# A change to a kernel

A Trainium2 kernel in Tile for eight cores. Each change is traced through the code before it is run; then its result is given, and at the end why.

## The inputs

From the reference program:

~~~python
D_MODEL = 1024
BATCH = 1
SEQ = 256
DEPTH = 1
CHUNK = 64
Q_BLOCK = 128
MIX_WIDTH = D_MODEL
FOX_HEAD_DIM = 64
FOX_WIDTH = MIX_WIDTH // 2
FOX_HEADS = FOX_WIDTH // FOX_HEAD_DIM
GLA_HEADS = 4
GLA_VAL_WIDTH = MIX_WIDTH - FOX_WIDTH
GLA_VAL_DIM = GLA_VAL_WIDTH // GLA_HEADS
GLA_KEY_WIDTH = GLA_VAL_WIDTH // 2
GLA_KEY_DIM = GLA_KEY_WIDTH // GLA_HEADS
GLA_GATE_RANK = 16
GLA_GATE_TAU = 16.0
N_EXPERTS = 32
TOP_K = 4
D_FF = D_MODEL
SWIGLU_LIMIT = 7.0
SWIGLU_ALPHA = 1.702
EPS = 1e-5
PROJ_SPLITS = (FOX_WIDTH, FOX_WIDTH, FOX_WIDTH, FOX_HEADS,
               GLA_KEY_WIDTH, GLA_KEY_WIDTH, GLA_VAL_WIDTH, GLA_GATE_RANK, GLA_VAL_WIDTH)
PROJ_WIDTH = sum(PROJ_SPLITS)
kernel_name = "hybrid_fox_gla_moe_block"
_drawn_inputs = setup_float32
def setup_float32(seed: int = 0) -> dict:
    key = jax.random.key(0)
    ks = jax.random.split(key, 20)
    f32 = jnp.float32
    nrm = lambda k, shape, s: jax.random.normal(k, shape, f32) * s
    return {
        "x": jax.random.normal(ks[0], (BATCH, SEQ, D_MODEL), f32),
        "norm1_g": 1.0 + nrm(ks[1], (DEPTH, D_MODEL), 0.02),
        "w_in": nrm(ks[2], (DEPTH, D_MODEL, PROJ_WIDTH), D_MODEL ** -0.5),
        "fox_f_bias": jnp.linspace(1.0, 5.0, FOX_HEADS, dtype=f32)[None] + nrm(ks[3], (DEPTH, FOX_HEADS), 0.1),
        "gla_gate_up": nrm(ks[4], (DEPTH, GLA_GATE_RANK, GLA_KEY_WIDTH), GLA_GATE_RANK ** -0.5),
        "gla_gate_bias": nrm(ks[5], (DEPTH, GLA_KEY_WIDTH), 0.1),
        "gla_norm_g": 1.0 + nrm(ks[6], (DEPTH, GLA_VAL_DIM), 0.02),
        "w_out": nrm(ks[7], (DEPTH, MIX_WIDTH, D_MODEL), MIX_WIDTH ** -0.5),
        "norm2_g": 1.0 + nrm(ks[8], (DEPTH, D_MODEL), 0.02),
        "router_w": nrm(ks[9], (DEPTH, D_MODEL, N_EXPERTS), D_MODEL ** -0.5),
        "router_b": nrm(ks[10], (DEPTH, N_EXPERTS), 0.01),
        "exp_w_in": nrm(ks[11], (DEPTH, N_EXPERTS, D_MODEL, 2 * D_FF), D_MODEL ** -0.5),
        "exp_b_in": nrm(ks[12], (DEPTH, N_EXPERTS, 2 * D_FF), 0.02),
        "exp_w_out": nrm(ks[13], (DEPTH, N_EXPERTS, D_FF, D_MODEL), D_FF ** -0.5),
        "exp_b_out": nrm(ks[14], (DEPTH, N_EXPERTS, D_MODEL), 0.02),
        "final_g": 1.0 + nrm(ks[15], (D_MODEL,), 0.02),
    }
def setup_float32(seed=0):
    import zlib
    import numpy as np
    out = dict(_drawn_inputs(seed))
    spreads = {}
    factors = {'exp_b_in': 5.509, 'exp_b_out': 6.386, 'final_g': 2.861}
    for name, (base, spread) in spreads.items():
        noise = np.random.default_rng([zlib.crc32(name.encode()), seed]).standard_normal(out[name].shape)
        drawn = base * np.exp(spread * noise) if base else spread * noise
        out[name] = __import__('jax').numpy.asarray(drawn.astype(out[name].dtype))
    for name, factor in factors.items():
        out[name] = (out[name] * factor).astype(out[name].dtype)
    return out
def setup_inputs():
    return {k: jnp.asarray(v).astype(jnp.bfloat16) for k, v in setup_float32(0).items()}
~~~

## The kernel

This version passes the check below.

~~~python
from contextlib import ExitStack
import concourse.bass as bass
from concourse import mybir
ALL = ("core_a", "core_b", "hbm")
BF = mybir.dt.bfloat16
F32 = mybir.dt.float32
HF = mybir.dt.float16
OP = mybir.AluOpType
AF = mybir.ActivationFunctionType
AX = mybir.AxisListType
RG = [list(range(8))]
EPS = 1e-5
CAP = 64
NEG = -1.0e30
DEPTH = 3
A2A = "R (S p) (g f) -> S (p g) R f"
AGP = "R (p g) f -> S (R p) (g f)"
PG = dict(p=16, g=8)
def input_shard_spec():
    return {
        "exp_w_in": (None, ALL, None, None),
        "exp_b_in": (None, ALL, None),
        "exp_w_out": (None, ALL, None, None),
        "exp_b_out": (None, ALL, None),
    }
def kernel(tc, ins, outs):
    nc = tc.nc
    V, A, G, PE, SP = nc.vector, nc.scalar, nc.gpsimd, nc.tensor, nc.sync
    ds = bass.ds
    out = outs[0]
    x = ins["x"]
    psp = SP.partition_id()
    pac = A.partition_id()
    pgp = G.partition_id()
    pdv = V.partition_id()
    def after(inst, prev, sync=False):
        cls = mybir.DependencyClass.Sync if sync else mybir.DependencyClass.NoSync
        tc.add_manual_dep(inst.ins, prev.ins.name,
                          mybir.DependencyInfo(cls, mybir.DependencyReason.DATA), reason="order")
    class Chain:
        def __init__(self):
            self.prev = None
        def __call__(self, inst):
            if self.prev is not None:
                after(inst, self.prev)
            self.prev = inst
            return inst
    peq, acq, dvq = Chain(), Chain(), Chain()
    with ExitStack() as stack:
        wp = stack.enter_context(tc.sbuf_pool(name="wring", bufs=1))
        sb = stack.enter_context(tc.sbuf_pool(name="keep", bufs=1))
        pp = stack.enter_context(tc.psum_pool(name="ps", bufs=8))
        mstack = ExitStack()
        mx = mstack.enter_context(tc.sbuf_pool(name="mix", bufs=1))
        def bank(dt=F32):
            return pp.tile([128, 512] if dt == F32 else [128, 1024], dt, tag="b", name="b")
        A.preload_act_table_set("natural_log_exp_and_others")
        X = [mx.tile([128, 1024], BF, name=f"X{a}") for a in range(2)]
        SP.dma_start(out=X[0][:], in_=x[0, 0:128, :])
        A.dma_start(out=X[1][:], in_=x[0, 128:256, :])
        wv = ins["w_in"][0].rearrange("(k p) c -> p k c", p=128)
        wqk = mx.tile([128, 8, 128], BF, name="wqk")
        wgt = mx.tile([128, 8, 80], BF, name="wgt")
        wn = mx.tile([128, 8, 321], BF, name="wn")
        def wload(eng, dst, off, n):
            eng.dma_start(out=dst, in_=wv[:, :, ds(off, n)])
        wload(SP, wgt[:, :, 0:64], (psp // 2) * 64 + 1544, 64)
        wload(A, wgt[:, :, 64:80], 2568, 16)
        wload(SP, wn[:, :, 64:128], (psp // 2) * 64 + 1800, 64)
        wload(A, wn[:, :, 320:321], pac + 1536, 1)
        wload(SP, wn[:, :, 128:192], psp * 64 + 2056, 64)
        wload(A, wn[:, :, 192:256], (pac + 1 - (pac % 2) * 2) * 64 + 2056, 64)
        wload(SP, wn[:, :, 0:64], psp * 64 + 1024, 64)
        wload(A, wn[:, :, 256:320], pac * 64 + 2584, 64)
        wload(SP, wqk[:, :, 0:64], psp * 64, 64)
        wload(A, wqk[:, :, 64:128], pac * 64 + 512, 64)
        wor = mx.tile([128, 1024], BF, name="wor")
        SP.dma_start(out=wor[0:64, :], in_=ins["w_out"][0, ds(psp * 64, 64), :])
        SP.dma_start(out=wor[64:128, :], in_=ins["w_out"][0, ds(psp * 64 + 512, 64), :])
        ident = sb.tile([128, 128], BF, name="ident")
        identf = sb.tile([128, 128], F32, name="identf")
        identh = sb.tile([128, 128], HF, name="identh")
        onesb = sb.tile([128, 128], BF, name="onesb")
        V.memset(onesb[:], 1.0)
        epst = sb.tile([128, 1], F32, name="epst")
        V.memset(epst[:], EPS)
        def sel(outap, inap, op, base, pattern, cm, fill=0.0):
            G.affine_select(out=outap, in_=inap, compare_op=op, fill=fill, base=base,
                            pattern=pattern, channel_multiplier=cm)
        sel(ident[:], onesb[:], OP.is_equal, 0, [[-1, 128]], 1)
        g1r = mx.tile([8, 128], BF, name="g1r")
        G.dma_start(out=g1r[:], in_=ins["norm1_g"][0].rearrange("(k p) -> k p", p=128))
        fb = mx.tile([128, 1], BF, name="fb")
        G.dma_start(out=fb[:], in_=ins["fox_f_bias"][0:1, ds(pgp, 1)].to_broadcast([128, 1]))
        up = mx.tile([32, 64], BF, name="up")
        G.dma_start(out=up[0:16, :], in_=ins["gla_gate_up"][0, :, ds((pgp // 2) * 64, 64)])
        G.dma_start(out=up[16:17, :], in_=ins["gla_gate_bias"][0:1, ds((pgp // 2) * 64, 64)])
        V.tensor_copy(identh[:], ident[:])
        V.tensor_copy(identf[:], ident[:])
        nuinc = mx.tile([128, 256], BF, name="nuinc")
        V.memset(nuinc[:], -1.0)
        sel(nuinc[:, 0:128], nuinc[:, 0:128], OP.is_ge, 0, [[1, 128]], -1)
        m1 = mx.tile([128, 128], BF, name="m1")
        sel(m1[:], onesb[:], OP.is_gt, 0, [[-1, 128]], 1)
        m0 = mx.tile([128, 128], BF, name="m0")
        h0 = mx.tile([128, 128], BF, name="h0")
        V.memset(m0[64:128, :], 0.0)
        V.memset(h0[64:128, :], 0.0)
        V.memset(h0[0:64, :], 1.0)
        V.tensor_copy(m0[0:64, :], m1[0:64, :])
        negm = mx.tile([128, 128], BF, name="negm")
        V.memset(negm[:], 0.0)
        sel(negm[:], negm[:], OP.is_ge, 0, [[-1, 128]], 1, fill=NEG)
        glT = mx.tile([32, 256], HF, name="glT")
        V.memset(glT[:], 1.0)
        ustr = sb.tile([128, 128], BF, name="ustr")
        sel(ustr[:], onesb[:], OP.is_gt, 0, [[1, 128]], -1)
        iot = sb.tile([128, CAP], F32, name="iot")
        G.iota(iot[:], pattern=[[1, CAP]], base=1, channel_multiplier=0, allow_small_or_imprecise_dtypes=True)
        blk = sb.tile([128, 128], F32, name="blk")
        V.memset(blk[:], 1.0)
        bv = blk[:].rearrange("q (p g) -> q p g", g=8)
        sel(bv, bv, OP.is_ge, 0, [[-8, 16], [0, 8]], 1)
        sel(bv, bv, OP.is_ge, 7, [[8, 16], [0, 8]], -1)
        selb = sb.tile([128, 4, CAP], BF, name="selb")
        V.memset(selb[:], 1.0)
        sel(selb[:], selb[:], OP.is_equal, 0, [[-1, 4], [0, CAP]], 1)
        bi = sb.tile([128, 2048], BF, name="bi")
        V.memset(bi[:], 0.0)
        bo = sb.tile([128, 1024], BF, name="bo")
        V.memset(bo[:], 0.0)
        cT = sb.tile([128, 2, 128], HF, name="cT")
        V.memset(cT[:], 0.0)
        ng = mx.tile([128, 64], BF, name="ng")
        G.dma_start(out=ng[:], in_=ins["gla_norm_g"][0:1, ds((pgp % 2) * 64, 64)].to_broadcast([128, 64]))
        xo = sb.tile([128, 2, 2, 64], BF, name="xo")
        xov = x[0].rearrange("(a q) (c g f) -> a c q g f", a=2, c=2, f=64)
        for a in range(2):
            for c in range(2):
                G.dma_start(out=xo[:, a, c, :], in_=xov[a, c, ds(pgp * 16, 16), :, :])
        g2t = sb.tile([128, 2, 64], BF, name="g2t")
        gft = sb.tile([128, 2, 64], BF, name="gft")
        rw = sb.tile([128, 8, 32], BF, name="rw")
        rwv = ins["router_w"][0].rearrange("(c g f) e -> c f g e", c=2, f=64)
        for c in range(2):
            for t, nm_ in ((g2t, ins["norm2_g"][0]), (gft, ins["final_g"])):
                v_ = nm_.rearrange("(c g f) -> c g f", c=2, f=64)[c]
                G.dma_start(out=t[:, c, :], in_=v_.unsqueeze(0).to_broadcast([16, 8, 64]))
            G.dma_start(out=rw[c * 64:(c + 1) * 64, :, :], in_=rwv[c])
        rb = sb.tile([32, 32], BF, name="rb")
        G.dma_start(out=rb[:], in_=ins["router_b"][0:1, :].to_broadcast([32, 32]))
        G.dma_start(out=bi[0:4, :], in_=ins["exp_b_in"][0])
        G.dma_start(out=bo[0:4, :], in_=ins["exp_b_out"][0])
        ss = mx.tile([128, 2], F32, name="ss")
        sq = mx.tile([128, 1024], BF, name="sq")
        r1 = mx.tile([128, 2], F32, name="r1")
        xn = [mx.tile([128, 1024], HF, name=f"xn{a}") for a in range(2)]
        g1p = bank(BF)
        PE.transpose(g1p[:, 0:8], g1r[:], ident[0:8, 0:8])
        g1T = mx.tile([128, 8], F32, name="g1T")
        V.tensor_copy(g1T[:], g1p[:, 0:8])
        xT = mx.tile([128, 8, 256], HF, name="xT")
        for a in range(2):
            A.activation(sq[:], X[a][:], AF.Square, accum_out=ss[:, a:a + 1])
            A.activation(r1[:, a:a + 1], ss[:, a:a + 1], AF.Ln, scale=1.0 / 1024, bias=epst[:, 0:1])
            A.activation(r1[:, a:a + 1], r1[:, a:a + 1], AF.Exp, scale=-0.5)
            V.tensor_scalar(xn[a][:], X[a][:], r1[:, a:a + 1], None, OP.mult)
            tp = bank(HF)
            for k in range(8):
                PE.transpose(tp[:, k * 128:(k + 1) * 128], xn[a][:, k * 128:(k + 1) * 128], identh[:])
            if a == 0:
                V.tensor_tensor(xT[:, :, 0:128], tp[:].rearrange("p (k t) -> p k t", k=8),
                                g1T[:].unsqueeze(2).to_broadcast([128, 8, 128]), OP.mult)
            else:
                for k in range(8):
                    A.activation(xT[:, k, 128:256], tp[:, k * 128:(k + 1) * 128], AF.Copy, scale=g1T[:, k:k + 1])
        pgt = bank()
        for k in range(8):
            PE.matmul(pgt[0:80, 0:256], wgt[:, k, :], xT[:, k, :], start=(k == 0), stop=(k == 7))
        gqT = mx.tile([64, 256], HF, name="gqT")
        V.tensor_copy(glT[0:16, :], pgt[64:80, 0:256])
        A.activation(gqT[:], pgt[0:64, 0:256], AF.Copy, scale=0.125)
        vv = mx.tile([128, 2, 64], HF, name="vv")
        gk = mx.tile([128, 2, 64], F32, name="gk")
        gv = mx.tile([128, 2, 128], HF, name="gv")
        go = mx.tile([128, 2, 64], F32, name="go")
        Z = mx.tile([128, 2, 65], F32, name="Z")
        fbf = mx.tile([128, 1], F32, name="fbf")
        V.tensor_copy(fbf[:], fb[:])
        pz = bank()
        for a in range(2):
            PE.matmul(pz[:, a * 64:(a + 1) * 64], glT[0:17, a * 128:(a + 1) * 128], up[0:17, :], start=True, stop=True)
        V.tensor_copy(Z[:, :, 0:64], pz[:, 0:128].rearrange("p (a c) -> p a c", a=2))
        pns = []
        for a in range(2):
            pn = bank()
            for k in range(8):
                PE.matmul(pn[:, 0:321], xT[:, k, a * 128:(a + 1) * 128], wn[:, k, :], start=(k == 0), stop=(k == 7))
            V.tensor_scalar(Z[:, a, 64:65], pn[:, 320:321], fbf[:, 0:1], None, OP.add)
            pns.append(pn)
        az = mx.tile([128, 2, 65], F32, name="az")
        ls = mx.tile([128, 2, 65], HF, name="ls")
        V.scalar_tensor_tensor(az[:], Z[:], -1.0, Z[:], OP.mult, OP.max)
        A.activation(az[:], az[:], AF.Exp, scale=-1.0)
        A.activation(az[:], az[:], AF.Ln, bias=1.0)
        V.scalar_tensor_tensor(ls[:], Z[:], 0.0, az[:], OP.min, OP.subtract)
        for a in range(2):
            pn = pns[a]
            V.tensor_copy(gk[:, a, :], pn[:, 64:128])
            A.copy(gv[:, a, :], pn[:, 128:256])
            A.copy(vv[:, a, :], pn[:, 0:64])
            V.tensor_copy(go[:, a, :], pn[:, 256:320])
        pqk = bank()
        for k in range(8):
            PE.matmul(pqk[:, 0:256], wqk[:, k, :], xT[:, k, :], start=(k == 0), stop=(k == 7))
        qT = mx.tile([64, 256], HF, name="qT")
        kT = mx.tile([64, 256], HF, name="kT")
        A.activation(qT[:], pqk[0:64, 0:256], AF.Copy, scale=0.125)
        V.tensor_copy(kT[:], pqk[64:128, 0:256])
        pk = bank()
        pkv = pk[:, 0:384].rearrange("p (i c) -> p i c", i=6)
        PE.matmul(pkv[:, 0:3, :], m1[:], ls[:, 0:1, 0:64].to_broadcast([128, 3, 64]), start=True, stop=False, skip_group_check=True)
        PE.matmul(pkv[:, 4, :], m1[:], ls[:, 1, 0:64], start=False, stop=False, skip_group_check=True)
        PE.matmul(pkv[:, 3:6:2, :], m0[:], ls[:, :, 0:64], start=False, stop=False, skip_group_check=True)
        PE.matmul(pkv[:, 1, :], h0[:], ls[:, 1, 0:64], start=False, stop=False, skip_group_check=True)
        PE.matmul(pkv[:, 2, :], onesb[:], ls[:, 1, 0:64], start=False, stop=True, skip_group_check=True)
        ek = mx.tile([128, 6, 64], F32, name="ek")
        A.activation(ek[:], pkv, AF.Exp, scale=1.0 / 16)
        kd = mx.tile([128, 6, 64], HF, name="kd")
        V.tensor_tensor(kd[:, 0:4, :], ek[:, 0:4, :], gk[:, 0:1, :].to_broadcast([128, 4, 64]), OP.mult)
        V.tensor_tensor(kd[:, 4:6, :], ek[:, 4:6, :], gk[:, 1:2, :].to_broadcast([128, 2, 64]), OP.mult)
        pr_ = mx.tile([128, 2, 256], F32, name="pr_")
        pb = mx.tile([128, 2, 256], HF, name="pb")
        sm = mx.tile([128, 2], F32, name="sm")
        nm = mx.tile([128, 2], F32, name="nm")
        sc = []
        for a in range(2):
            n = 128 * (a + 1)
            s_ = bank()
            PE.matmul(s_[:, 0:n], ls[:, 0, 64:65].to_broadcast([128, 128]), nuinc[:, 0:n], start=True, stop=False, skip_group_check=True)
            if a == 1:
                PE.matmul(s_[:, 128:256], ls[:, 1, 64:65].to_broadcast([128, 128]), nuinc[:, 0:128], start=False, stop=False, skip_group_check=True)
            PE.matmul(s_[:, a * 128:n], ident[:], negm[:], start=False, stop=False, skip_group_check=True)
            sc.append(s_)
        for a in range(2):
            n = 128 * (a + 1)
            s_ = sc[a]
            PE.matmul(s_[:, 0:n], qT[:, a * 128:(a + 1) * 128], kT[:, 0:n], start=False, stop=True, skip_group_check=True)
            V.tensor_reduce(nm[:, a:a + 1], s_[:, 0:n], AX.X, OP.max, negate=True)
            A.activation(pr_[:, a, 0:n], s_[:, 0:n], AF.Exp, bias=nm[:, a:a + 1], accum_out=sm[:, a:a + 1])
            V.reciprocal(sm[:, a:a + 1], sm[:, a:a + 1])
            V.tensor_scalar(pb[:, a, 0:n], pr_[:, a, 0:n], sm[:, a:a + 1], None, OP.mult)
        pst = bank()
        psv = pst[0:64, :].rearrange("p (j v) -> p j v", j=4)
        PE.matmul(psv[:, 1, :], kd[:, 0, :], gv[:, 0, :], start=True, stop=False, skip_group_check=True)
        PE.matmul(psv[:, 2, :], kd[:, 1, :], gv[:, 0, :], start=False, stop=False, skip_group_check=True)
        PE.matmul(psv[:, 3, :], kd[:, 2, :], gv[:, 0, :], start=False, stop=False, skip_group_check=True)
        PE.matmul(psv[:, 3, :], kd[:, 4, :], gv[:, 1, :], start=False, stop=False, skip_group_check=True)
        PE.matmul(psv[:, 0, :], kd[0:64, 3, :], gv[0:64, 0, :], start=False, stop=False, skip_group_check=True)
        PE.matmul(psv[:, 2, :], kd[0:64, 5, :], gv[0:64, 1, :], start=False, stop=True, skip_group_check=True)
        stb = mx.tile([64, 4, 128], HF, name="stb")
        V.tensor_copy(stb[:, 0:2, :], psv[:, 0:2, :])
        A.copy(stb[:, 2:4, :], psv[:, 2:4, :])
        po = bank()
        for j in range(4):
            a, h = j // 2, j % 2
            PE.matmul(po[h * 64:h * 64 + 64, a * 128:(a + 1) * 128], gqT[:, j * 64:(j + 1) * 64], stb[:, j, :],
                      start=True, stop=True)
        eg = mx.tile([128, 2, 64], F32, name="eg")
        G.tensor_scalar(eg[:], go[:], -80.0, None, OP.max)
        A.activation(eg[:], eg[:], AF.Exp, scale=-1.0)
        G.tensor_scalar(eg[:], eg[:], 1.0, None, OP.add)
        V.reciprocal(eg[:], eg[:])
        G.tensor_tensor(eg[:], eg[:], go[:], OP.mult)
        G.tensor_tensor(eg[:], eg[:], ng[:].unsqueeze(1).to_broadcast([128, 2, 64]), OP.mult)
        ptp = bank(HF)
        PE.transpose(ptp[:, 0:128], pb[:, 0, 0:128], identh[:])
        PE.transpose(ptp[:, 128:256], pb[:, 1, 0:128], identh[:])
        PE.transpose(ptp[:, 256:384], pb[:, 1, 128:256], identh[:])
        pT = mx.tile([128, 384], HF, name="pT")
        V.tensor_copy(pT[:], ptp[:, 0:384])
        feat = mx.tile([128, 256], HF, name="feat")
        pf = bank()
        PE.matmul(pf[0:64, 0:256], vv[:, 0, :], pT[:, 0:256], start=True, stop=False, skip_group_check=True)
        PE.matmul(pf[0:64, 128:256], vv[:, 1, :], pT[:, 256:384], start=False, stop=True, skip_group_check=True)
        A.copy(feat[0:64, :], pf[0:64, 0:256])
        so = mx.tile([128, 2], F32, name="so")
        for a in range(2):
            A.activation(sq[:, 0:128], po[:, a * 128:(a + 1) * 128], AF.Square, accum_out=so[:, a:a + 1])
        A.activation(so[:], so[:], AF.Ln, scale=1.0 / 128, bias=epst[:, 0:1])
        A.activation(so[:], so[:], AF.Exp, scale=-0.5)
        gl = mx.tile([128, 2, 64], HF, name="gl")
        ptg = bank(HF)
        for a in range(2):
            V.scalar_tensor_tensor(gl[:, a, :], po[:, a * 128:a * 128 + 64], so[:, a:a + 1], eg[:, a, :], OP.mult, OP.mult)
            PE.transpose(ptg[0:64, a * 128:(a + 1) * 128], gl[:, a, :], identh[:])
        V.tensor_copy(feat[64:128, :], ptg[0:64, 0:256])
        part = [sb.tile([128, 2, 512], HF, name=f"part{c}", tag=f"part{c}") for c in range(2)]
        recv = [sb.tile([128, 8, 2, 64], HF, name=f"recv{c}") for c in range(2)]
        with tc.collective(replica_groups=RG, shared_outs=[recv[0][:], recv[1][:]], sems=2) as cc:
            inc = [0, 0]
            for c in range(2):
                for a in range(2):
                    pw = bank()
                    PE.matmul(pw[:], feat[:, a * 128:(a + 1) * 128], wor[:, c * 512:(c + 1) * 512], start=True, stop=True)
                    V.tensor_copy(part[c][:, a, 0:256], pw[:, 0:256])
                    A.copy(part[c][:, a, 256:512], pw[:, 256:512])
                    inc[c] += cc.remote_dma_broadcast_einops(recv[c][:, :, a, :], part[c][:, a, :], remote_sem=cc.sems[c],
                                                             rearrange=A2A, sizes=PG)
            for c in range(2):
                cc.wait_inc(cc.sems[c], inc[c], acquire=[recv[c][:]])
        mstack.close()
        eb = stack.enter_context(tc.sbuf_pool(name="exp", bufs=1, reuse_waits="tile"))
        sq2 = eb.tile([128, 128], BF, name="sq2")
        hh = sb.tile([128, 2, 2, 64], F32, name="hh")
        s2 = sb.tile([128, 2], F32, name="s2")
        r2 = sb.tile([128, 2], F32, name="r2")
        n2f = sb.tile([128, 2, 2, 64], F32, name="n2f")
        n2b = sb.tile([128, 2, 2, 64], HF, name="n2b")
        N2 = [sb.tile([128, 1024], HF, name=f"N2_{a}") for a in range(2)]
        cmb = sb.tile([32, 32], F32, name="cmb")
        N2c = sb.tile([128, 2, 32], F32, name="N2c")
        nTh = sb.tile([128, 2, 128], HF, name="nTh")
        nTl = sb.tile([128, 2, 128], HF, name="nTl")
        def sum8(rc, dst, add):
            ph = bank()
            for r in range(8):
                PE.matmul(ph[:, 0:128], ident[:], rc[:, r, :, :], start=(r == 0), stop=(r == 7))
            V.tensor_tensor(dst, ph[:, 0:128].rearrange("p (a f) -> p a f", a=2), add, OP.add)
        with tc.collective(replica_groups=RG, shared_outs=[N2[0][:], N2[1][:], N2c[:]], sems=2) as cc:
            for c in range(2):
                sum8(recv[c], hh[:, :, c, :], xo[:, :, c, :])
            for a in range(2):
                A.activation(sq2[:], hh[:, a, :, :], AF.Square, accum_out=s2[:, a:a + 1])
            pb_ = bank()
            PE.matmul(pb_[:, 0:2], blk[:], s2[:], start=True, stop=True)
            A.activation(r2[:], pb_[:, 0:2], AF.Ln, scale=1.0 / 1024, bias=epst[:, 0:1])
            A.activation(r2[:], r2[:], AF.Exp, scale=-0.5)
            inc1 = 0
            pnt = bank()
            for a in range(2):
                V.scalar_tensor_tensor(n2f[:, a, :, :], hh[:, a, :, :], r2[:, a:a + 1], g2t[:], OP.mult, OP.mult)
                A.copy(n2b[:, a, :, :], n2f[:, a, :, :])
                for c in range(2):
                    inc1 += cc.remote_dma_broadcast_einops(N2[a][:, c * 512:(c + 1) * 512], n2b[:, a, c, :], remote_sem=cc.sems[0],
                                                           repeat=AGP, sizes=PG)
                PE.transpose(pnt[:, a * 128:(a + 1) * 128], n2f[:, a, :, :].rearrange("p c f -> p (c f)"), identf[:])
            pntv = pnt[:, 0:256].rearrange("p (a q) -> p a q", a=2)
            V.tensor_copy(nTh[:], pntv)
            V.tensor_tensor(nTl[:], pntv, nTh[:], OP.subtract)
            plg = bank()
            i = 0
            for t in (nTh, nTl):
                for g in range(8):
                    lv = t[:].rearrange("f a (p g) -> f g a p", g=8)[:, g, :, :]
                    PE.matmul(plg[0:32, 0:32], lv, rw[:, g, :], start=(i == 0), stop=(i == 15))
                    i += 1
            lg = sb.tile([32, 32], F32, name="lg")
            V.tensor_tensor(lg[:], plg[0:32, 0:32], rb[:], OP.add)
            m8 = sb.tile([32, 8], F32, name="m8")
            V.max(m8[:], lg[:])
            nmx = sb.tile([32, 1], F32, name="nmx")
            V.tensor_scalar(nmx[:], m8[:, 0:1], -1.0, None, OP.mult)
            ex = sb.tile([32, 32], F32, name="ex")
            lastexp = A.activation(ex[:], lg[:], AF.Exp, bias=nmx[:, 0:1])
            gs = sb.tile([32, 1], F32, name="gs")
            exm = sb.tile([32, 32], F32, name="exm")
            V.scalar_tensor_tensor(exm[:], lg[:], m8[:, 3:4], ex[:], OP.is_ge, OP.mult, accum_out=gs[:, 0:1])
            V.reciprocal(gs[:], gs[:])
            V.tensor_scalar(cmb[:], exm[:], gs[:, 0:1], None, OP.mult)
            inc2 = cc.remote_dma_broadcast_einops(N2c[:], cmb[:], remote_sem=cc.sems[1], repeat="R (a p) e -> S (R p) a e",
                                                  sizes=dict(p=16, a=2))
            cc.wait_inc(cc.sems[0], inc1, acquire=[N2[0][:], N2[1][:]])
            cc.wait_inc(cc.sems[1], inc2, acquire=[N2c[:]])
        silu_set = A.preload_act_table(AF.Silu)
        after(silu_set, lastexp)
        chunks = {}
        order = []
        for pr in range(2):
            for e in (2 * pr, 2 * pr + 1):
                order += [("i", e, k, 0) for k in range(8)]
            for q in range(4):
                order += [("o", pr, h, q) for h in range(2)]
        prev = []
        for key in order:
            kind, e, k, c = key
            t = wp.tile([128, 2048], BF, tag="w", name="w", bufs=32)
            if kind == "i":
                d = SP.dma_start(out=t[:], in_=ins["exp_w_in"][0, e, k * 128:(k + 1) * 128, :])
            else:
                tv = t[:].rearrange("p (e j f) -> p e j f", e=2, j=4)
                nj = 2 if key == order[-1] else 4
                for j0 in range(0, 4, nj):
                    for i in range(2):
                        r0 = k * 512 + j0 * 128
                        src = ins["exp_w_out"][0, 2 * e + i, r0:r0 + nj * 128, c * 256:(c + 1) * 256].rearrange("(j p) f -> p j f", p=128)
                        d = SP.dma_start(out=tv[:, i, j0:j0 + nj, :], in_=src)
                        if i == 0 and j0 == 0 and len(prev) >= DEPTH:
                            after(d, prev[-DEPTH], sync=True)
                        if i == 0 and j0 == 0 and key == order[-2]:
                            gate = d
            chunks[key] = t
            if kind == "i" and len(prev) >= DEPTH:
                after(d, prev[-DEPTH], sync=True)
            prev.append(d)
        cl = eb.tile([128, 2, 4], F32, name="cl")
        mk = eb.tile([128, 2, 4], HF, name="mk")
        nsel = N2c[:, :, ds(pdv * 4, 4)]
        V.tensor_scalar(mk[:], nsel, 0.0, None, OP.is_gt)
        V.tensor_copy(cl[:], nsel)
        ppos = bank()
        PE.matmul(ppos[:, 0:8], ustr[:], mk[:].rearrange("p a e -> p (a e)"), start=True, stop=False, skip_group_check=True)
        PE.matmul(ppos[:, 4:8], onesb[:], mk[:, 0, :], start=False, stop=True, skip_group_check=True)
        pos = eb.tile([128, 2, 4], F32, name="pos")
        V.scalar_tensor_tensor(pos[:], ppos[:, 0:8].rearrange("p (a e) -> p a e", a=2), 1.0, mk[:], OP.add, OP.mult)
        ovm = eb.tile([128, 8], HF, name="ovm")
        V.tensor_scalar(ovm[:], pos[:].rearrange("p a e -> p (a e)"), float(CAP), None, OP.is_gt)
        pov = bank()
        PE.matmul(pov[:, 0:8], onesb[:], ovm[:], start=True, stop=True)
        ovs = eb.tile([1, 1], F32, name="ovs")
        V.tensor_reduce(ovs[:], pov[0:1, 0:8], AX.X, OP.max)
        ovi = eb.tile([1, 1], mybir.dt.int32, name="ovi")
        V.tensor_scalar(ovi[:], ovs[:], 0.0, None, OP.is_gt)
        P = eb.tile([128, 2, 4, CAP], HF, name="P")
        Pg = eb.tile([128, 2, 4, CAP], HF, name="Pg")
        for a in range(2):
            V.tensor_tensor(P[:, a, :, :], iot[:].unsqueeze(1).to_broadcast([128, 4, CAP]),
                            pos[:, a, :].unsqueeze(2).to_broadcast([128, 4, CAP]), OP.is_equal)
        xg = eb.tile([128, 8, 4 * CAP], HF, name="xg")
        for kk in range(4):
            px = bank()
            for k2 in range(2):
                k = kk * 2 + k2
                for a in range(2):
                    PE.matmul(px[:, k2 * 256:(k2 + 1) * 256], N2[a][:, k * 128:(k + 1) * 128],
                              P[:, a, :, :].rearrange("p e s -> p (e s)"), start=(a == 0), stop=(a == 1))
            (V.tensor_copy if kk % 2 == 0 else A.copy)(xg[:, 2 * kk:2 * kk + 2, :], px[:].rearrange("p (k s) -> p k s", k=2))
        clb = eb.tile([128, 2, 4], HF, name="clb")
        PgT = eb.tile([128, 2, 256], HF, name="PgT")
        ysb = [[eb.tile([128, 256], HF, name=f"ysb{pr}{q}") for q in range(4)] for pr in range(2)]
        def gates():
            V.tensor_copy(clb[:], cl[:])
            for a in range(2):
                G.tensor_tensor(Pg[:, a, :, :], P[:, a, :, :], cl[:, a, :].unsqueeze(2).to_broadcast([128, 4, CAP]), OP.mult)
            ptt = bank(HF)
            for pr in range(2):
                for a in range(2):
                    PE.transpose(ptt[:, pr * 256 + a * 128:pr * 256 + a * 128 + 128],
                                 Pg[:, a, 2 * pr:2 * pr + 2, :].rearrange("p e s -> p (e s)"), identh[:])
            V.tensor_copy(PgT[:], ptt[:, 0:512].rearrange("p (r t) -> p r t", r=2))
            pct = bank(HF)
            for a in range(2):
                PE.transpose(pct[0:4, a * 128:(a + 1) * 128], clb[:, a, :], identh[:])
            V.tensor_copy(cT[0:4, :, :], pct[0:4, 0:256].rearrange("p (a t) -> p a t", a=2))
        part2 = [[sb.tile([128, 512], HF, name=f"pt2{c}{a}") for a in range(2)] for c in range(2)]
        recv2 = [sb.tile([128, 8, 2, 64], HF, name=f"rc2{c}", tag=f"recv{c}") for c in range(2)]
        h2 = eb.tile([128, 2, 64], F32, name="h2")
        sq3 = eb.tile([128, 64], F32, name="sq3")
        hg = eb.tile([128, 2, 2, 64], F32, name="hg")
        s3 = eb.tile([128, 2, 2], F32, name="s3")
        r3 = eb.tile([128, 2], F32, name="r3")
        ob = [eb.tile([128, 2, 64], BF, name=f"ob{a}") for a in range(2)]
        def warm(t, n):
            for _ in range(n):
                peq(PE.matmul(t[:], ident[:], bo[:, 0:512], start=True, stop=True))
        def warm64(t, n):
            for _ in range(n):
                peq(PE.matmul(t[0:64, 0:256], ident[:, 0:64], bo[:, 0:256], start=True, stop=True))
        def gemm1(e, each=None):
            pg, pl = bank(), bank()
            def dst(m):
                return (pg if m < 8 else pl)[:, (m % 8) * 64:(m % 8) * 64 + 64]
            for m in range(16):
                peq(PE.matmul(dst(m), bi[:, m * 128:(m + 1) * 128], selb[:, e, :], start=(m % 8 == 0), stop=False, skip_group_check=True))
            for k in range(8):
                w = chunks[("i", e, k, 0)]
                for m in range(16):
                    peq(PE.matmul(dst(m), w[:, m * 128:(m + 1) * 128], xg[:, k, e * CAP:(e + 1) * CAP],
                                  start=False, stop=(k == 7), skip_group_check=True))
                if each is not None:
                    each(k)
            gm = eb.tile([128, 512], F32, name="gm", bufs=2)
            lm = eb.tile([128, 512], F32, name="lm", bufs=2)
            uu = eb.tile([128, 512], F32, name="uu", bufs=2)
            ac = eb.tile([128, 512], HF, name="ac", bufs=2)
            V.tensor_scalar(gm[:], pg[:], 7.0, None, OP.min)
            si = A.activation(uu[:], gm[:], AF.Silu, scale=1.702)
            V.tensor_scalar(lm[:], pl[:], 7.0, -7.0, OP.min, OP.max)
            V.scalar_tensor_tensor(ac[:], lm[:], 1.0, uu[:], OP.add, OP.mult)
            return ac, si
        def gemm2(pr, q, h, py, acts):
            w = chunks[("o", pr, h, q)][:].rearrange("p (e j f) -> p e j f", e=2, j=4)
            for jj in range(4):
                j = h * 4 + jj
                for i in range(2):
                    peq(PE.matmul(py[i * 64:i * 64 + 64, 0:256], acts[i][:, j * 64:(j + 1) * 64], w[:, i, jj, :],
                                  start=(j == 0), stop=(j == 7)))
        extra = eb.tile([128, 2, 1024], HF, name="extra")
        G.memset(extra[:], 0.0)
        def overflow():
            gx = eb.tile([128, 2, 4], F32, name="gx")
            acf = eb.tile([128, 256], HF, name="acf")
            xTf = [sb.tile([128, 4, 256], HF, name=f"xTf{i}", tag=f"part{i}") for i in range(2)]
            actT = [sb.tile([128, 2, 256], HF, name=f"actT{i}", tag=f"fin{i // 2}{i % 2}") for i in range(4)]
            V.scalar_tensor_tensor(gx[:], pos[:], float(CAP), cl[:], OP.is_gt, OP.mult)
            for kk in range(4):
                px = bank()
                for k2 in range(2):
                    for a in range(2):
                        k = kk * 2 + k2
                        PE.matmul(px[:, k2 * 256 + a * 128:k2 * 256 + a * 128 + 128], N2[a][:, k * 128:(k + 1) * 128], identh[:], start=True, stop=True)
                V.tensor_copy(xTf[kk // 2][:, (kk % 2) * 2:(kk % 2) * 2 + 2, :], px[:].rearrange("p (k t) -> p k t", k=2))
            def wload2(src, off):
                t = eb.tile([128, 8, 256], BF, name="wf", bufs=2)
                G.dma_start(out=t[:], in_=src.rearrange("(k p) c -> p k c", p=128)[:, :, off:off + 256])
                return t
            for e in range(4):
                one = selb[:, e, 0:1].to_broadcast([128, 128])
                for sl in range(4):
                    o0, o1 = sl * 256, 1024 + sl * 256
                    wg, wl = wload2(ins["exp_w_in"][0, e], o0), wload2(ins["exp_w_in"][0, e], o1)
                    for a in range(2):
                        ph = bank()
                        PE.matmul(ph[:, 0:256], one, bi[:, o0:o0 + 256], start=True, stop=False, skip_group_check=True)
                        PE.matmul(ph[:, 256:512], one, bi[:, o1:o1 + 256], start=False, stop=False, skip_group_check=True)
                        for k in range(8):
                            xk = xTf[k // 4][:, k % 4, a * 128:(a + 1) * 128]
                            PE.matmul(ph[:, 0:256], xk, wg[:, k, :], start=False, stop=(k == 7), skip_group_check=True)
                            PE.matmul(ph[:, 256:512], xk, wl[:, k, :], start=False, stop=(k == 7), skip_group_check=True)
                        gm = eb.tile([128, 512], F32, name="gm", bufs=2)
                        lm = eb.tile([128, 512], F32, name="lm", bufs=2)
                        uu = eb.tile([128, 512], F32, name="uu", bufs=2)
                        V.tensor_scalar(gm[:, 0:256], ph[:, 0:256], 7.0, None, OP.min)
                        A.activation(uu[:, 0:256], gm[:, 0:256], AF.Silu, scale=1.702)
                        V.tensor_scalar(lm[:, 0:256], ph[:, 256:512], 7.0, -7.0, OP.min, OP.max)
                        V.scalar_tensor_tensor(acf[:], lm[:, 0:256], 1.0, uu[:, 0:256], OP.add, OP.mult)
                        pt = bank(HF)
                        for i in range(2):
                            PE.transpose(pt[:, i * 128:(i + 1) * 128], acf[:, i * 128:(i + 1) * 128], identh[:])
                        V.tensor_copy(actT[sl][:, :, a * 128:(a + 1) * 128], pt[:, 0:256].rearrange("p (i t) -> p i t", i=2))
                for q in range(4):
                    w2 = wload2(ins["exp_w_out"][0, e], q * 256)
                    for a in range(2):
                        py = bank()
                        for j in range(8):
                            PE.matmul(py[:, 0:256], actT[j // 2][:, j % 2, a * 128:(a + 1) * 128], w2[:, j, :], start=(j == 0), stop=(j == 7))
                        gm = eb.tile([128, 512], F32, name="gm", bufs=2)
                        V.tensor_scalar(gm[:, 0:256], py[:, 0:256], gx[:, a, e:e + 1], 1.0 / 1.702, OP.mult, OP.mult)
                        xs = extra[:, a, q * 256:(q + 1) * 256]
                        V.tensor_tensor(xs, xs, gm[:, 0:256], OP.add)
        acts = [gemm1(0)[0], gemm1(1)[0]]
        ET = mybir.EngineType
        engs = (ET.PE, ET.Activation, ET.DVE, ET.Pool)
        flag = nc.values_load(ovi[0:1, 0:1], engines=engs, min_val=0, max_val=1)
        for arm in tc.Switch({e: flag for e in engs}, 2):
            if arm == 1:
                overflow()
        gates()
        for q in range(4):
            py = bank()
            for h in range(2):
                gemm2(0, q, h, py, acts)
            if q % 2 == 0:
                V.tensor_scalar(ysb[0][q][:], py[:, 0:256], 1.0 / 1.702, None, OP.mult)
            else:
                A.activation(ysb[0][q][:], py[:, 0:256], AF.Copy, scale=1.0 / 1.702)
        fin = [[sb.tile([128, 512], BF, name=f"fin{a}{c}", tag=f"fin{a}{c}") for c in range(2)] for a in range(2)]
        with tc.collective(replica_groups=RG, shared_outs=[recv2[0][:], recv2[1][:]], sems=2) as cc:
            a2, _ = gemm1(2)
            pas, phs, pys = {}, [], []
            def each(k):
                if 3 < k:
                    c, a = (k - 4) // 2, k % 2
                    t = pas[c, a] = bank()
                    peq(PE.matmul(t[:], cT[:, a, :], bo[:, c * 512:(c + 1) * 512], start=True, stop=False, skip_group_check=True))
                    peq(PE.matmul(t[:], identh[:], extra[:, a, c * 512:(c + 1) * 512], start=False, stop=False, skip_group_check=True))
                    for q in range(2):
                        peq(PE.matmul(t[:, q * 256:(q + 1) * 256], PgT[:, 0, a * 128:(a + 1) * 128], ysb[0][2 * c + q][:],
                                      start=False, stop=False, skip_group_check=True))
                if k == 7:
                    for a in range(2):
                        phs.append(bank())
                        peq(PE.matmul(phs[a][:, 0:128], identf[:], hh[:, a, :, :], start=True, stop=False, skip_group_check=True))
                    pys.append(bank())
                    warm(pys[0], 2)
            a3, lastsilu = gemm1(3, each)
            acts = [a2, a3]
            sqs = A.preload_act_table_set("sqrt_and_others")
            after(sqs, lastsilu)
            def total(c):
                p0, p1 = (phs[a][:, c * 64:(c + 1) * 64] for a in range(2))
                for r in range(8):
                    for a in range(2):
                        peq(PE.matmul(phs[a][:, c * 64:(c + 1) * 64], identh[:], recv2[c][:, r, a, :], start=False, stop=(r == 7), skip_group_check=True))
                A.activation(sq2[:, 0:64], p0, AF.Square, accum_out=s3[:, c, 0:1])
                dvq(V.tensor_copy(h2[:, c, :], p1))
                dvq(V.scalar_tensor_tensor(sq3[:], h2[:, c, :], 1.0, h2[:, c, :], OP.mult, OP.mult, accum_out=s3[:, c, 1:2]))
                dvq(V.tensor_tensor(hg[:, 0, c, :], p0, gft[:, c, :], OP.mult))
                dvq(V.tensor_tensor(hg[:, 1, c, :], h2[:, c, :], gft[:, c, :], OP.mult))
            inc = [0, 0]
            def combine(q):
                c, hs = q // 2, slice((q % 2) * 256, (q % 2) * 256 + 256)
                for a in range(2):
                    peq(PE.matmul(pas[c, a][:, hs], PgT[:, 1, a * 128:(a + 1) * 128], ysb[1][q][:], start=False, stop=True, skip_group_check=True))
                    (V.tensor_copy if a == 0 else A.copy)(part2[c][a][:, hs], pas[c, a][:, hs])
                    if q == 1:
                        after(G.tensor_copy(part2[0][a][0:1, 0:2], part2[0][a][0:1, 0:2]), gate, sync=True)
                    if q % 2 == 1:
                        inc[c] += cc.remote_dma_broadcast_einops(recv2[c][:, :, a, :], part2[c][a][:], remote_sem=cc.sems[c],
                                                                 rearrange=A2A, sizes=PG)
            for q in range(4):
                if q > 0:
                    pys.append(bank())
                py = pys[q]
                warm64(py, 2)
                gemm2(1, q, 0, py, acts)
                if q > 0:
                    combine(q - 1)
                if q < 3:
                    gemm2(1, q, 1, py, acts)
                else:
                    w = chunks[("o", 1, 1, 3)][:].rearrange("p (e j f) -> p e j f", e=2, j=4)
                    for j in (4, 6):
                        for i in range(2):
                            for jj in (j, j + 1):
                                peq(PE.matmul(py[i * 64:i * 64 + 64, 0:256], acts[i][:, jj * 64:(jj + 1) * 64], w[:, i, jj - 4, :],
                                              start=False, stop=(jj == 7)))
                V.tensor_scalar(ysb[1][q][:], py[:, 0:256], 1.0 / 1.702, None, OP.mult)
            combine(3)
            cc.wait_inc(cc.sems[0], inc[0], acquire=[recv2[0][:]])
            total(0)
            cc.wait_inc(cc.sems[1], inc[1], acquire=[recv2[1][:]])
        with tc.collective(replica_groups=RG, shared_outs=[fin[a][c][:] for a in range(2) for c in range(2)], sems=4) as cc:
            pb3 = bank()
            warm(pb3, 2)
            peq(PE.matmul(pb3[:, 0:2], blk[:], s3[:, 0, :], start=True, stop=False))
            total(1)
            peq(PE.matmul(pb3[:, 0:2], blk[:], s3[:, 1, :], start=False, stop=True))
            sr = A.activation(r3[:], pb3[:, 0:2], AF.Sqrt, scale=1.0 / 1024, bias=epst[:, 0:1])
            after(sr, sqs)
            V.reciprocal(r3[:], r3[:])
            V.tensor_scalar(ob[0][:], hg[:, 0, :, :], r3[:, 0:1], None, OP.mult)
            A.activation(ob[1][:], hg[:, 1, :, :], AF.Copy, scale=r3[:, 1:2])
            pieces = [(a, c) for a in range(2) for c in range(2)]
            got = [cc.remote_dma_broadcast_einops(fin[a][c][:], ob[a][:, c, :], remote_sem=cc.sems[n], repeat=AGP, sizes=PG)
                   for n, (a, c) in enumerate(pieces)]
            for n, (a, c) in enumerate(pieces):
                cc.wait_inc(cc.sems[n], got[n], acquire=[fin[a][c][:]])
                (SP if n % 2 == 0 else A).dma_start(out=out[0, a * 128:(a + 1) * 128, c * 512:(c + 1) * 512], in_=fin[a][c][:])
~~~

## The check

Each version is built for the chip and then run in the instruction-level simulator with its race detector on. The run must end, and the outputs must be finite and agree with the reference within bounds. A version can fail by a data race, a semaphore race, a deadlock, NaN or inf, wrong values, a read of memory that it has not written, or a refusal by the build. The simulator fills memory that was never written with NaN and refuses most reads of bytes that still belong to an earlier tile. Tile gives a tile its slot at its first write; tiles of one tag take their slots in the order in which the code first writes them, while other ready work may be reordered; a deadlock over slots is found when the kernel is built. The race detector takes semaphore waits and drains, with what follows from them, as order. Queue order serves between TensorE's matmuls and transposes, except in the row-tile case below; on another engine it does not order a compute instruction's write after an earlier compute instruction's read, whatever the distance. It also counts as data races, when nothing orders them, two engines on one PSUM bank and 32-partition quadrant, reads included; two matmuls from different row tiles of one tiling mode into one bank and quadrant; and two Pool instructions in which different Q7 cores both read or both write the same 16 partitions, the cores being counted from each operand's start partition. A wait on an engine's compute instruction covers its earlier compute instructions. Most reads of SBUF or PSUM bytes last written under another tensor's name are refused, padding included.

## Change 1, to the kernel above

~~~diff
--- before.py
+++ after.py
@@ -498,13 +498,15 @@
         extra = eb.tile([128, 2, 1024], HF, name="extra")
         G.memset(extra[:], 0.0)
         def overflow():
+            fb = [bank() for _ in range(3)]
+            hb = bank(HF)
             gx = eb.tile([128, 2, 4], F32, name="gx")
             acf = eb.tile([128, 256], HF, name="acf")
             xTf = [sb.tile([128, 4, 256], HF, name=f"xTf{i}", tag=f"part{i}") for i in range(2)]
             actT = [sb.tile([128, 2, 256], HF, name=f"actT{i}", tag=f"fin{i // 2}{i % 2}") for i in range(4)]
             V.scalar_tensor_tensor(gx[:], pos[:], float(CAP), cl[:], OP.is_gt, OP.mult)
             for kk in range(4):
-                px = bank()
+                px = fb[kk % 2]
                 for k2 in range(2):
                     for a in range(2):
                         k = kk * 2 + k2
@@ -520,7 +522,7 @@
                     o0, o1 = sl * 256, 1024 + sl * 256
                     wg, wl = wload2(ins["exp_w_in"][0, e], o0), wload2(ins["exp_w_in"][0, e], o1)
                     for a in range(2):
-                        ph = bank()
+                        ph = fb[a]
                         PE.matmul(ph[:, 0:256], one, bi[:, o0:o0 + 256], start=True, stop=False, skip_group_check=True)
                         PE.matmul(ph[:, 256:512], one, bi[:, o1:o1 + 256], start=False, stop=False, skip_group_check=True)
                         for k in range(8):
@@ -534,14 +536,14 @@
                         A.activation(uu[:, 0:256], gm[:, 0:256], AF.Silu, scale=1.702)
                         V.tensor_scalar(lm[:, 0:256], ph[:, 256:512], 7.0, -7.0, OP.min, OP.max)
                         V.scalar_tensor_tensor(acf[:], lm[:, 0:256], 1.0, uu[:, 0:256], OP.add, OP.mult)
-                        pt = bank(HF)
+                        pt = hb
                         for i in range(2):
                             PE.transpose(pt[:, i * 128:(i + 1) * 128], acf[:, i * 128:(i + 1) * 128], identh[:])
                         V.tensor_copy(actT[sl][:, :, a * 128:(a + 1) * 128], pt[:, 0:256].rearrange("p (i t) -> p i t", i=2))
                 for q in range(4):
                     w2 = wload2(ins["exp_w_out"][0, e], q * 256)
                     for a in range(2):
-                        py = bank()
+                        py = fb[a + 1]
                         for j in range(8):
                             PE.matmul(py[:, 0:256], actT[j // 2][:, j % 2, a * 128:(a + 1) * 128], w2[:, j, :], start=(j == 0), stop=(j == 7))
                         gm = eb.tile([128, 512], F32, name="gm", bufs=2)
@@ -549,12 +551,6 @@
                         xs = extra[:, a, q * 256:(q + 1) * 256]
                         V.tensor_tensor(xs, xs, gm[:, 0:256], OP.add)
         acts = [gemm1(0)[0], gemm1(1)[0]]
-        ET = mybir.EngineType
-        engs = (ET.PE, ET.Activation, ET.DVE, ET.Pool)
-        flag = nc.values_load(ovi[0:1, 0:1], engines=engs, min_val=0, max_val=1)
-        for arm in tc.Switch({e: flag for e in engs}, 2):
-            if arm == 1:
-                overflow()
         gates()
         for q in range(4):
             py = bank()
@@ -569,20 +565,32 @@
             a2, _ = gemm1(2)
             pas, phs, pys = {}, [], []
             def each(k):
-                if 3 < k:
-                    c, a = (k - 4) // 2, k % 2
-                    t = pas[c, a] = bank()
-                    peq(PE.matmul(t[:], cT[:, a, :], bo[:, c * 512:(c + 1) * 512], start=True, stop=False, skip_group_check=True))
-                    peq(PE.matmul(t[:], identh[:], extra[:, a, c * 512:(c + 1) * 512], start=False, stop=False, skip_group_check=True))
-                    for q in range(2):
-                        peq(PE.matmul(t[:, q * 256:(q + 1) * 256], PgT[:, 0, a * 128:(a + 1) * 128], ysb[0][2 * c + q][:],
-                                      start=False, stop=False, skip_group_check=True))
+                if k == 4:
+                    pys.append(bank())
+                    warm(pys[0], 1)
+                if k == 5:
+                    warm(pys[0], 1)
+                    ET = mybir.EngineType
+                    engs = (ET.PE, ET.Activation, ET.DVE, ET.Pool)
+                    flag = nc.values_load(ovi[0:1, 0:1], engines=engs, skip_runtime_bounds_check_because="0 or 1 by the comparison that writes it")
+                    for arm in tc.Switch({e: flag for e in engs}, 2):
+                        if arm == 1:
+                            overflow()
+                if k > 5:
+                    c = k - 6
+                    for a in range(2):
+                        t = pas[c, a] = bank()
+                        peq(PE.matmul(t[:], cT[:, a, :], bo[:, c * 512:(c + 1) * 512], start=True, stop=False, skip_group_check=True))
+                        for q in range(2):
+                            peq(PE.matmul(t[:, q * 256:(q + 1) * 256], PgT[:, 0, a * 128:(a + 1) * 128], ysb[0][2 * c + q][:],
+                                          start=False, stop=False, skip_group_check=True))
                 if k == 7:
                     for a in range(2):
                         phs.append(bank())
                         peq(PE.matmul(phs[a][:, 0:128], identf[:], hh[:, a, :, :], start=True, stop=False, skip_group_check=True))
-                    pys.append(bank())
-                    warm(pys[0], 2)
+                    for c in range(2):
+                        for a in range(2):
+                            peq(PE.matmul(pas[c, a][:], identh[:], extra[:, a, c * 512:(c + 1) * 512], start=False, stop=False, skip_group_check=True))
             a3, lastsilu = gemm1(3, each)
             acts = [a2, a3]
             sqs = A.preload_act_table_set("sqrt_and_others")
~~~

### Trace

1. Hunks, in diff order.
 - `overflow()` head: adds `fb` (three F32 banks) and `hb` (one HF bank), tag "b".
 - `px = fb[kk % 2]`, `ph = fb[a]`, `pt = hb`, `py = fb[a + 1]` replace a fresh `bank()` per use.
 - The `values_load` and `tc.Switch` before `gates()` are removed.
 - `each`: k=4 creates and warms `pys[0]`; k=5 warms it again, loads the flag and runs the Switch; k=6 and k=7 open `pas[c, 0]` and `pas[c, 1]` for c=k-6; k=7 opens two `phs` and adds `extra` to all four `pas`.
 - `min_val=0, max_val=1` becomes `skip_runtime_bounds_check_because=...`.

2. Names and legality. `fb` is also the fox bias tile outside. Inside `overflow` the assignment makes it local, and the outer one was last read by `V.tensor_copy(fbf[:], fb[:])`. `hb` is HF with 1024 columns, matching the transpose input `acf` (HF) and `identh` (HF). All other operands keep their shapes.

3. Does any reused bank corrupt a sum? `px`: kk=0 to 3 uses fb0, fb1, fb0, fb1. Each trip writes four 128-column pieces with `start=True, stop=True`, and `V.tensor_copy` reads all 512. No piece accumulates, so clearing the bank's bits costs nothing. `ph`: a=0 on fb0, a=1 on fb1. The first matmul starts the bank, the second with `start=False` meets clear bits in columns 256:512 and overwrites, then eight k add. The Trainium skill's PSUM page states this rule: a starting matmul clears the bits of the whole bank on the written quadrants, and a later one without it overwrites where the bit is clear. `py`: a=0 on fb1, a=1 on fb2, `start=(j == 0)` to `stop=(j == 7)`, read 0:256 only. For the next use, e.g. fb1 going from `ph` (sl=3, a=1) to `py` (q=0, a=0), the PE write follows V's reads `gm` and `lm` through the tile's tracked dependencies. `hb`: two transposes fill 0:256 and V reads 0:256. No unwritten column is read.

4. Are four banks free at the Switch? Tiles with open uses at k=5 are `pg`, `pl` of `gemm1(3)` and `pys[0]`: three. The banks of `gemm1(2)` are released by its `V.tensor_scalar(gm...)` and `V.tensor_scalar(lm...)`, which precede in code. `gates` and the four first-pair `py` have been read by V or A, also earlier in code. 3 + 4 = 7 of 8, so the arm fits without needing a release from behind the Switch.

5. After the Switch, first writes in order: `pas[0,0]`, `pas[0,1]` at k=6 (live 3+2=5), `pas[1,0]`, `pas[1,1]` at k=7 (7), `phs[0]` (8), `phs[1]` (9). Does the ninth deadlock? It needs `pg` or `pl` back. `each(7)` is called after the m loop of k=7, so every matmul into `pg` stands before it in the `peq` chain. `V.tensor_scalar(gm[:], pg[:], 7.0, ...)` depends on those matmuls and on no later PE instruction, and its `gm` slot (bufs=2) is free because the earlier users are read in code before it. It is ready work that may be placed ahead. The passing order also has nine here, with `pys[0]` as the ninth taking the same release.

6. Might slots rotate instead, so that `pas[0,1]` must take `pg`'s? In the old order `pys[2]` would, on rotation, need `pas[0,0]`, which `combine(1)` releases only after `gemm2(1, 2, 0)` writes `pys[2]`. That would be a cycle in a version that builds, so any free slot serves. Counting on: at `pys[1]`, live are `pys[0]`, four `pas`, two `phs`, then `pys[1]`: eight, with `pg` and `pl` gone. `pys[2]` takes `pys[0]`'s slot after `ysb[1][0]` is written; `pys[3]` takes that of `pys[1]`. The counts agree with the old schedule.

7. Does an open accumulation suffer from the Switch? `pg` and `pl` have had k=0 to 5 added; the arm's starting matmuls fall in other banks, and bits are cleared only in the bank written. k=6 and k=7 add with `start=False` to bits still set.

8. `pas` sums. Per (c, a): the bias term starts the full 512 columns; two PgT products add to 0:256 and 256:512; at k=7 identh times `extra` adds; `combine(q)` adds the last. For q=3: `pas[1, a][:, 256:512]`, opened at k=7. Each of the four pairs is opened once and gets `extra` once. Only the order of terms changed.

9. Does `extra` reach PE in its final value? `G.memset(extra[:], 0.0)` stands before; the arm's `V.tensor_tensor(xs, xs, ...)` stands in the Switch; all reads are at k=7, after it. The read at the old k=4 place is gone. Either arm leaves `extra` fully written.

10. Shared SBUF tags. `fin` is now named by `sb.tile` before `actT`, both on tags fin00 to fin11, one slot each. Would `actT` wait for `fin`? The slot goes at the first write: `actT` in the arm, `fin` in the third collective. `actT` is finished by `py`'s matmuls in the arm, and the collective that shares `fin` opens later. `xTf` on part0 and part1 follows the first collective's sends; `part2` has its own tags. `gm`, `lm`, `uu` run gemm1(2), arm, gemm1(3), each read before the next needs the slot.

11. Moved reads: `pos`, `cl`, `N2`, `selb`, `bi`, `identh` are in keep or exp and are not overwritten in between; `recv2` reuses only the recv tags. `ovi` is written by V long before. `bo` for the `pys[0]` warm-up is written at the start, and `gemm2` later starts its own columns.

12. Removed block: its waits were on `ovi`, the arm's tiles and engines. `gates()` reads `cl` and `P`, whose writers precede it, and does not touch `extra`. Nothing else relied on the join.

13. Order around the Switch. The `peq` chain goes from `warm` before it to the first k=6 matmul after it; previously it went from gemm1(1) to gemm2 across the same Switch. The arm uses PE, ACT, DVE and Pool, the four in `engs`; its weight loads are on Pool. SP keeps streaming: chunk ("i",3,5) is the 38th of a 32-slot ring and needs chunk 5, read in gemm1(0). The arm holds Silu, and `sqs` follows `lastsilu`, later than the arm.

14. Is the arm inside the second collective a cycle between cores? It waits on no peer: all `remote_dma_broadcast_einops` and `wait_inc` lines come after it. A core that takes the arm only delays its sends. Whether the builder accepts a Switch inside `tc.collective`, and a flag with no stated bounds, is in lines left out; the Trainium skill does not say. The flag is 0 or 1 by `OP.is_gt`.

15. Weighing. The riskiest new access is `phs[1]` as ninth tile on eight banks, closed by the `gm` and `lm` reads that need only matmuls already issued. Next is `extra` read after the arm, closed by its place at k=7. No printed line gives a race, stale read or wrong sum; what remains is an unseen builder refusal. The forecast is a pass.

Verdict before the run: it passes the check (chance of passing: 73 in 100).

### Result

The version passed the check.

## Why change 1 passed

A near version deadlocked:

~~~text
concourse.bass_interp.DeadlockException: Deadlock detected!
Tile b_1390 (needed by I-1380, BassTileSwitchBlock from kernel.py::574) is waiting for a slot of tag 'b' (without tag= or offset=, a tile's tag is its name) of pool 'ps' (bufs=8); only 3 of that tag's slots are held (by b_1257, b_1258, b_1355), but this control-flow block can't start until as many are free as its body uses.
If the tiles on a line above must be live at the same time, raise bufs= for their tag or give some of them another tag.
Core 0, ins I-2871, InstMatmult from kernel.py::581 deadlocked waiting for instruction I-2843, InstMatmult from kernel.py::546 to start in instruction I-2871
[cut]
~~~

From that version to this one:

~~~diff
--- before.py
+++ after.py
@@ -499,4 +499,6 @@
         G.memset(extra[:], 0.0)
         def overflow():
+            fb = [bank() for _ in range(3)]
+            hb = bank(HF)
             gx = eb.tile([128, 2, 4], F32, name="gx")
             acf = eb.tile([128, 256], HF, name="acf")
@@ -505,5 +507,5 @@
             V.scalar_tensor_tensor(gx[:], pos[:], float(CAP), cl[:], OP.is_gt, OP.mult)
             for kk in range(4):
-                px = bank()
+                px = fb[kk % 2]
                 for k2 in range(2):
                     for a in range(2):
@@ -521,5 +523,5 @@
                     wg, wl = wload2(ins["exp_w_in"][0, e], o0), wload2(ins["exp_w_in"][0, e], o1)
                     for a in range(2):
-                        ph = bank()
+                        ph = fb[a]
                         PE.matmul(ph[:, 0:256], one, bi[:, o0:o0 + 256], start=True, stop=False, skip_group_check=True)
                         PE.matmul(ph[:, 256:512], one, bi[:, o1:o1 + 256], start=False, stop=False, skip_group_check=True)
@@ -535,5 +537,5 @@
                         V.tensor_scalar(lm[:, 0:256], ph[:, 256:512], 7.0, -7.0, OP.min, OP.max)
                         V.scalar_tensor_tensor(acf[:], lm[:, 0:256], 1.0, uu[:, 0:256], OP.add, OP.mult)
-                        pt = bank(HF)
+                        pt = hb
                         for i in range(2):
                             PE.transpose(pt[:, i * 128:(i + 1) * 128], acf[:, i * 128:(i + 1) * 128], identh[:])
@@ -542,5 +544,5 @@
                     w2 = wload2(ins["exp_w_out"][0, e], q * 256)
                     for a in range(2):
-                        py = bank()
+                        py = fb[a + 1]
                         for j in range(8):
                             PE.matmul(py[:, 0:256], actT[j // 2][:, j % 2, a * 128:(a + 1) * 128], w2[:, j, :], start=(j == 0), stop=(j == 7))
~~~

The riskiest place is the Switch now standing inside `gemm1(3)`. At k=5 the banks `pg` and `pl` hold open sums, and `pys[0]` has just been warmed. None of the three can be given back before the block: `pg` and `pl` wait for the k=6 and k=7 matmuls, `pys[0]` for its second-pair `gemm2`.

The rule comes from the near version's message: a control-flow block "can't start until as many are free as its body uses". Eight minus three leaves five.

The near version called `bank()` afresh for every `px`, `ph`, `pt` and `py`: 4 + 4·(16 + 8) = 100 tiles. Five free slots were too few. The exact demand is not printed, but it lies between six and eight: the original's arm makes the same 100 tiles and passed where all eight could be free. The message lists "only 3" held (by b_1257, b_1258, b_1355), likely `pg`, `pl` and `pys[0]`. A later matmul, I-2871, waits for I-2843 from line 546, which the last hunk above (from old line 542) shows to be the arm's `py` matmul.

`fb = [bank() for _ in range(3)]` and `hb = bank(HF)` cut the body to four tiles, and 3 + 4 = 7 fits in 8. Each reused bank is restarted by `start=True` or overwritten by transposes after its V reads.

In the original kernel the Switch stood after `gemm1(1)`, so no open bank straddled it.

On a chip. No chip run of this version is shown, and a pass in the simulator leaves that open.

The trace in hindsight. Step 4 decided it: three straddling banks plus four in the arm, seven of eight. It lacked the rule that the block needs its slots free before starting, yet tested the right sum.

Step 10 is false in "`fin` in the third collective": `fin` is shared by the fourth. Step 14 is false in "inside the second collective": the Switch stands in the third, which shares `recv2`. Neither changes the conclusion.

Step 15 names `phs[1]` as riskiest, but the near version's run puts the danger at the Switch.

Step 14 left open whether the builder takes a Switch inside `tc.collective` and a flag without bounds; the pass settles both. The ninth-bank count of step 5 is settled too. Step 6's slot choice rested on inference from a version that builds.

To carry over. When a Switch moves to a point where PSUM tiles are still open, count the slots held by those that the arm's body does not use and add the slots the arm's body uses, which for an arm with many fresh tiles may be all of the tag's `bufs`; the sum must fit in `bufs` before the block can start.
